# A change to a kernel

A Trainium2 kernel in raw Bass. Each change is traced through the code before it is run; then its result is given, and at the end why.

## The inputs

From the reference program:

~~~python
D_MODEL = 1024
BATCH = 1
SEQ = 512
DEPTH = 2
DEC_BATCH = 8
DEC_SEQ = 1
PAST_LEN = 1024
PAGE_SIZE = 128
DN_HEADS = 4
DN_DK = 128
DN_DV = 128
DN_CONV = 4
DN_CHUNK = 64
DA_HEADS = 4
DA_DH = 64
DA_DV = 2 * DA_DH
FFN_DIM = ((8 * D_MODEL // 3 + 127) // 128) * 128
PLE_DIM = 256
Q_BLOCK = 128
RMS_EPS = 1e-6
DN_QK = DN_HEADS * DN_DK
DN_V = DN_HEADS * DN_DV
DN_CONV_CH = 2 * DN_QK + DN_V
DA_QK = DA_HEADS * 2 * DA_DH
DA_V = DA_HEADS * DA_DV
IN_WIDTHS = (DN_CONV_CH, DN_V, DN_HEADS, DN_HEADS, DA_QK, DA_QK, DA_V, D_MODEL, D_MODEL)
D_IN = DN_CONV_CH + DN_V + 2 * DN_HEADS + 2 * DA_QK + DA_V + 2 * D_MODEL
kernel_name = "hybrid_deltanet_diffattn_macaron_step"
~~~

The reference program's inputs, by name, type and shape:

~~~text
x_prompt: float32 [1, 512, 1024]
x_sample: float32 [8, 1, 1024]
cache_k: float32 [2, 80, 128, 4, 128]
cache_v: float32 [2, 80, 128, 4, 128]
state_delta: float32 [2, 8, 4, 128, 128]
state_conv: float32 [2, 8, 3, 1536]
page_table: int32 [8, 8]
p_prompt: float32 [2, 1, 512, 256]
p_sample: float32 [2, 8, 1, 256]
norm_ffn1: float32 [2, 1024]
ffn1_w1: float32 [2, 1024, 2816]
ffn1_w3: float32 [2, 1024, 2816]
ffn1_w2: float32 [2, 2816, 1024]
norm_mix: float32 [2, 1024]
w_in: float32 [2, 1024, 5640]
dn_conv_w: float32 [2, 4, 1536]
dn_a_log: float32 [2, 4]
dn_dt_bias: float32 [2, 4]
dn_norm: float32 [2, 128]
da_lambda_q1: float32 [2, 64]
da_lambda_k1: float32 [2, 64]
da_lambda_q2: float32 [2, 64]
da_lambda_k2: float32 [2, 64]
da_norm: float32 [2, 128]
w_a: float32 [2, 512, 1024]
w_b: float32 [2, 512, 1024]
w_o: float32 [2, 1024, 1024]
norm_ffn2: float32 [2, 1024]
ffn2_w1: float32 [2, 1024, 2816]
ffn2_w3: float32 [2, 1024, 2816]
ffn2_w2: float32 [2, 2816, 1024]
norm_ple: float32 [2, 1024]
w_ple_gate: float32 [2, 1024, 1024]
w_ple: float32 [2, 256, 1024]
norm_final: float32 [1024]
~~~

## The kernel

This version passes the check below. Parts that the changes do not touch are left out, as marked.

~~~python
import math
from contextlib import ExitStack
import numpy as np
import concourse.bass as bass
from concourse import mybir
ALU = mybir.AluOpType
ACT = mybir.ActivationFunctionType
AXX = mybir.AxisListType.X
F32 = mybir.dt.float32
R32 = mybir.dt.float32r
I32 = mybir.dt.int32
P = 128
D = 1024
KD = D // P
SEQ = 512
# ... lines 16 to 21 stand in the diff
KF = FF // P
PLE = 256
# ... lines 24 to 35 left out
U_CONV, U_Z, U_Q, U_K, U_V, NU = 0, 12, 16, 20, 24, 28
SCALE = HD ** -0.5
NEG = -1.0e30
C_ID, C_ONE, C_SLOPE, C_LI, C_OML, C_EPS, C_FOLD, NCC = 0, 128, 256, 260, 262, 264, 266, 274
B_UP1, B_IN, B_GATE, B_O, B_UP2, B_PLE, NB = 0, 38, 52, 64, 68, 106, 112
# ... lines 41 to 43 left out
CH = 64
# ... lines 45 to 104 left out
class Track:
    def __init__(self, sem, steps, iters, bias):
        self.sem, self.steps, self.iters, self.bias, self.count = sem, steps, iters, bias, 0
    def at(self, step, layer, i=0):
        n = len(self.steps)
        return layer * (self.iters * n) + i * n + (self.bias + self.steps.index(step) + 1)
    def on(self, step, layer):
        self.count = self.count + 1
        assert self.at(step, layer) == self.bias + self.count, (step, layer, self.count)
        return self.sem
    def begin(self, layer, i=0):
        n = len(self.steps)
        return layer * (self.iters * n) + i * n + self.bias
def hybrid_trunk(nc, A, O):
    ctx = ExitStack()
    with ctx:
        base = [(nc.sbuf_base + 31) // 32 * 32]
        def at(name, shape, dt, offset):
            return nc.alloc_sbuf_tensor_at(name, shape, dt, offset=offset)
        def size(shape):
            return (int(np.prod(shape[1:])) * 4 + 31) // 32 * 32
        class Region:
            def __init__(self, start):
                self.at = start
            def sb(self, name, shape, dt=F32):
                t = at(name, shape, dt, self.at)
                self.at += size(shape)
                return t
        top = Region(base[0])
# ... lines 134 to 141 stand in the diff
        whi_at = top.at
        whi = sb("whi", [P, 2, 2048], R32)
        wlo_at = top.at
        wlo = sb("wlo", [P, 2, 2048], R32)
        CC = sb("CC", [P, NCC])
        R = sb("R", [P, T])
        acc = sb("acc", [P, T])
        par = sb("par", [P, G_LAM])
        gains, convw, bcast = par[:, G_GAIN:G_CONV], par[:, G_CONV:G_VEC], par[:, G_VEC:G_LAM]
        gda = sb("gda", [P, 1])
        nlam = sb("nlam", [P, 1])
# ... lines 153 to 167 stand in the diff
        U = mix.sb("U", [P, NU, T])
        cm_at = mix.at
# ... lines 170 to 196 left out
        wbg = s0.sb("wbg", [P, KD, 32])
        BA = s0.sb("BA", [P, T])
# ... lines 199 to 211 left out
        x0 = Region(raw_at)
# ... lines 213 to 218 left out
        S, Sd, vn = hr.sb("S", [P, 2, H, P]), hr.sb("Sd", [P, H, P]), hr.sb("vn", [P, 2, 2 * P])
# ... lines 220 to 223 left out
        Lx, Lb = (at(n, [P, SEQ], F32, tmp_at + 2048 * m) for m, n in enumerate(("Lx", "Lb")))
        Zx, Eb = (at(n, [P, SEQ], F32, tb_at + 2048 * m) for m, n in enumerate(("Zx", "Eb")))
        Es = at("Es", [P, PAST], F32, tmp_at)
        Osb = at("Osb", [P, SEQ], F32, scr_at + 13312)
        bias = [at(f"bias{n}", [P, SEQ], F32, o) for n, o in enumerate((h_at + 2 * T * 4, scr_at + 13312))]
        qz = at("qz", [P, NSEQ * 129], F32, pt_at)
        vtok = at("vtok", [P, 2, SEQ], F32, tb_at)
# ... lines 231 to 241 stand in the diff
        lpr = z.sb("lpr", [P, 4 * HD])
# ... lines 243 to 248 stand in the diff
        ident = CC[:, C_ID:C_ID + P]
        ones = CC[:, C_ONE:C_ONE + P]
        eps = CC[:, C_EPS:C_EPS + 1]
# ... lines 252 to 259 left out
        block_done = sem("block_done")
        half_done = sem("half_done")
        half_evac = sem("half_evac")
        evac = sem("evac")
        hh_ready = sem("hh_ready")
        h_ready = sem("h_ready")
        h_free = sem("h_free")
        ple_half, pg_ready, sg_ready, x_ready6 = (sem(n) for n in ("ple_half", "pg_ready", "sg_ready", "x_ready6"))
# ... lines 268 to 270 left out
        rt_ready = sem("rt_ready")
        a_done = sem("a_done")
        hl_done, hg_done = sem("hl_done"), sem("hg_done")
        ta_ready, silu_done = sem("ta_ready"), sem("silu_done")
        g_ready, gh_done, gl_done = sem("g_ready"), sem("gh_done"), sem("gl_done")
        outs = sem("outs")
        passed = {n: sem(f"passed_{n}") for n in ("sp", "pe", "dve", "act", "pool")}
        NORMS = 4
# ... lines 279 to 287 stand in the diff
        PAGES_HELD = [s * NPAGE + h * 4 + g for h in range(2) for s in range(NSEQ) if h or s > 3 for g in range(4)]
        VALUES = (1, 1, 1, 2, 1, 0, 1, 2, 1, 0, 1, 2, 0, 0, 0, 1, 1, 1)
# ... lines 290 to 304 left out
        t_dve = track("t_dve", "csam ba bt ax g kdx sexp sab")
        t_act = track("t_act", "csam w beta softplus decays asam")
        l_act = track("l_act", "sq0 sq1 rt0 rt1", 4)
# ... lines 308 to 336 left out
        n_act = track("n_act", " ".join(f"rt{k - 1} sq{k} yh{k - 1}" if k else "sq0" for k in range(8)) + " rt7 yh7")
# ... lines 338 to 348 left out
        def cache_pages(sp_, cache, L, t, known):
            s, half = (t % NSEQ, t // NSEQ) if t < 16 else ((t - 16) // 2, t % 2)
            for g in range(4):
                n = s * NPAGE + half * 4 + g
                pg = known[n] if n in known else page_index(sp_, n)
# ... lines 354 to 486 left out
        def rows(o):
# ... lines 488 to 492 left out
        TB, UB, WB = (4, 0), (5, 1), (7, 2)
# ... lines 494 to 500 stand in the diff
                    if each and k:
# ... lines 502 to 514 stand in the diff
            def banks_ready(L, u):
                pe.wait_ge(evac, L * NE + u + 1)
            def h_wait(L, nj):
                def wait(k):
                    pe.wait_ge(h_ready, L * NH + (FREE + KD * nj + k + 1))
# ... lines 520 to 531 stand in the diff
                    if m == 0:
                        if i % 8:
                            pe.wait_ge(half_evac, L * 16 + i)
                        else:
                            banks_ready(L, u)
                    elif i:
                        pe.wait_ge(evac, L * NE + u + FREE)
                    for k in range(KD):
                        o = k * 256 + m * P
# ... lines 541 to 550 stand in the diff
            def norm_sum(L, nj):
                if L == 0 and nj == 0:
# ... lines 553 to 559 stand in the diff
                    pe.wait_ge(first_lo, 1)
                elif k == KD // 2:
                    split_ready(0, 0)
                h_wait(0, 0)(k)
# ... lines 564 to 570 stand in the diff
            def ffn(L, nb, ub, nj, hid):
                first_pair(L, nb, ub, nj)
                with pe.Fori(1, KF // 2) as i:
                    for p in range(2):
                        block8(L, nb + 2 * i + p, ub + 2 * i + p, p, nj)
                with pe.Fori(0, KD // 2) as i:
                    for j in range(4):
                        m, hf = j // 2, j % 2
                        split_ready(L, nb + KF + 4 * i + j)
# ... lines 580 to 586 stand in the diff
                out = ps[part(b), where[0], where[1]]
                return nc.tensor.matmul(out, in_, CC[0:rows, C_ID:C_ID + rows], start=True, stop=True)
            for L in range(DEPTH):
                ffn(L, 0, 0, 0, 0)
                first_pair(L, 38, 30, 1)
                with pe.Fori(1, 3) as i:
                    for p in range(2):
                        block8(L, 38 + 2 * i + p, 30 + 2 * i + p, p, 1)
                def l2_sum(i, p):
                    pe.wait_ge(l_act.sem, l_act.at(f"sq{p}", L, i))
                    if i or p:
                        pe.wait_ge(l_act.sem, l_act.at("rt0", L, i) if p else l_act.at("rt1", L, i - 1))
# ... lines 599 to 606 stand in the diff
                pe.wait_ge(t_act.sem, t_act.at("w", L))
                pe.wait_ge(evac, L * NE + (37 + FREE))
# ... lines 609 to 616 stand in the diff
                    for b in range(2):
                        nc.tensor.matmul(ps[part(b), 6, n * 8:n * 8 + 8], BA[:, n * CH:(n + 1) * CH], CC[:, C_FOLD:C_FOLD + 2 * H],
                                         start=True, stop=True)
                nc.tensor.matmul(ps[0:NSEQ, 6, 64:72], BA[:, SEQ:T], CC[:, C_FOLD:C_FOLD + 2 * H], start=True, stop=True
                                 ).then_inc(t_pe.on("tok", L), 1)
# ... lines 622 to 626 left out
                pe.wait_ge(t_dve.sem, t_dve.at("g", L))
# ... lines 628 to 637 left out
                pe.wait_ge(t_dve.sem, t_dve.at("sexp", L))
                pe.wait_ge(t_dve.sem, t_dve.at("bt", L))
# ... lines 640 to 653 left out
                        pe.wait_ge(l_dve.sem, l_dve.at("n1", L, 3))
# ... lines 655 to 727 left out
                            pe.wait_ge(s_dve.sem, s_dve.at("cols", L))
# ... lines 729 to 755 left out
                        pe.wait_ge(q_dve.sem, q_dve.at("k0", L))
# ... lines 757 to 948 left out
                def head_sum(k):
                    pe.wait_ge(n_act.sem, n_act.at(f"sq{k}", L))
                    if k > 1:
                        pe.wait_ge(n_act.sem, n_act.at(f"rt{k - 2}", L))
# ... lines 953 to 960 stand in the diff
                    if j == 0:
# ... lines 962 to 965 left out
                pe.wait_ge(evac, L * NE + (52 + FREE))
                for t, (i, j) in enumerate(AB):
                    n = B_GATE + 8 + i
                    if j == 0:
                        split_ready(L, n)
# ... lines 971 to 979 stand in the diff
                stand(pe, "pe")
                for i in range(4):
# ... lines 982 to 988 stand in the diff
                        norm_sum(L, 3)
                for i in range(4):
                    split_ready(L, B_PLE + 2 + i)
                    banks_ready(L, 98 + i)
# ... lines 993 to 1003 stand in the diff
                    h, l = whi[:, 1, o:o + P], wlo[:, 1, o:o + P]
                    for n, (w, x) in enumerate(((h, Hh), (h, Hl), (l, Hh))):
                        last = nc.tensor.matmul(ps[:, 6 + c, 0:HT], w, x[:, k, c * HT:(c + 1) * HT],
# ... lines 1007 to 1015 left out
        def split_chunk_act(act, L, nj, m, par, ready):
            ready()
            act.wait_ge(h_ready, L * NH + KD * nj + m + 1)
            nc.scalar.activation(ta[:, par, :], Xc(m), ACT.Square).then_inc(sq_ready, 1)
            nc.scalar.activation(col(Hh, m), Xc(m), ACT.Copy, scale=gain(L, nj, m)).then_inc(hh_ready, 1)
        def split_chunk_dve(dve, L, nj, m, par):
            dve.drain()
            dve.wait_ge(sq_ready, L * NH + KD * nj + m + 1)
            nc.vector.tensor_tensor(acc[:, :], acc[:, :], ta[:, par, :], ALU.add).then_inc(acc_ready, 1)
            dve.wait_ge(hh_ready, L * NH + KD * nj + m + 1)
            nc.vector.scalar_tensor_tensor(out=col(Hl, m), in0=Xc(m), scalar=gain(L, nj, m), in1=col(Hh, m).bitcast(F32),
                                           op0=ALU.mult, op1=ALU.subtract).then_inc(h_ready, 1)
        def col(t, m):
            return t[:, bass.ds(m, 1), :].rearrange("p o t -> p (o t)")
        def Xc(m):
            return col(X, m)
# ... lines 1032 to 1036 left out
        def _(act):
            def A_(out, in_, func, **kw):
                return nc.scalar.activation(out, in_, func, **kw)
            def hi(L, n, p, i_half, cols=2048):
                act.wait_ge(block_done, L * NB + n + 1)
                act.wait_ge(raw_ready[p], L * (NB // 2 * 32) + i_half * 32 + 32)
# ... lines 1043 to 1049 stand in the diff
                with act.Fori(0, KF // 2) as i:
                    for p in range(2):
                        m = 2 * i + p
                        hi(L, nb + m + 2, p, i + (nb // 2 + 1))
                        act.wait_ge(ta_ready, L * 2 * KF + m + (hid * KF + 1))
                        A_(ta[:, p, :], ta[:, p, :], ACT.Silu).then_inc(silu_done, 1)
                        act.wait_ge(g_ready, L * 2 * KF + m + (hid * KF + 1))
                        A_(col(Gh, m), tb[:, p, :], ACT.Copy).then_inc(gh_done, 1)
# ... lines 1058 to 1063 left out
                if hid:
                    act.wait_ge(p_load, L * 16 + 16)
                    A_(PTh[:, :, :], PT[:, :, :], ACT.Copy).then_inc(p_act.sem, 1)
# ... lines 1067 to 1077 left out
            A_(whi[:, 0, 0:1024], raw[:, 0, 0:1024], ACT.Copy).then_inc(first_hi, 1)
# ... lines 1079 to 1093 left out
            for L in range(DEPTH):
# ... lines 1095 to 1102 left out
                act.wait_ge(t_dve.sem, t_dve.at("csam", L))
                A_(U[:, 0:NCONV, SEQ:T], csam[:, :, :], ACT.Silu).then_inc(t_act.on("csam", L), 1)
# ... lines 1105 to 1108 left out
                def l2_squares(i):
                    for p in range(2):
                        if i:
                            act.wait_ge(l_pe.sem, l_pe.at(f"sum{p}", L, i - 1))
                        A_(tb[:, p, :], U[:, i + 4 * p, :], ACT.Square).then_inc(l_act.sem, 1)
                def l2_root(i, p):
# ... lines 1115 to 1121 stand in the diff
                hi(L, 47, 1, 23)
                l2_root(0, 0)
# ... lines 1124 to 1126 left out
                act.wait_ge(t_dve.sem, t_dve.at("bt", L))
                A_(beta[:, :, :], bt[:, 0, :, :], ACT.Sigmoid).then_inc(t_act.on("beta", L), 1)
                act.wait_ge(t_dve.sem, t_dve.at("ax", L))
# ... lines 1130 to 1133 left out
                A_(sp[:, :, :], sp[:, :, :], ACT.Ln, bias=1.0).then_inc(t_act.on("softplus", L), 1)
# ... lines 1135 to 1142 left out
                act.wait_ge(t_dve.sem, t_dve.at("kdx", L))
# ... lines 1144 to 1155 left out
                        act.wait_ge(l_dve.sem, l_dve.at("n1", L, 3))
# ... lines 1157 to 1165 left out
                def first(G):
# ... lines 1167 to 1249 left out
                def head_square(k):
# ... lines 1251 to 1254 left out
                    A_(tb[:, k % 2, :], U[:, 8 + k if k < 4 else U_Q + k - 4, :], ACT.Square).then_inc(n_act.on(f"sq{k}", L), 1)
                    if k == 0:
                        for z in range(4):
                            A_(U[:, U_Z + z, :], U[:, U_Z + z, :], ACT.Silu)
                def head_root(k):
# ... lines 1260 to 1266 stand in the diff
                head_square(0)
                for j in range(8):
# ... lines 1269 to 1272 left out
                    act.wait_ge(evac, L * NE + (44 + j) + (FREE + 1))
# ... lines 1274 to 1276 left out
                for i in range(4):
                    hi(L, B_GATE + 10 + i, i % 2, 31 + i // 2)
                    act.wait_ge(g_dve.sem, g_dve.at(f"m{i}", L))
                    A_(Mh[:, 2 * i:2 * i + 2, :], sg[:, 0, 2 * i:2 * i + 2, :], ACT.Copy).then_inc(g_act.on(f"h{i}", L), 1)
# ... lines 1281 to 1286 left out
                for i in range(3):
                    if i < 2 or L + 1 < DEPTH:
                        hi(L, B_PLE + 4 + i, i % 2, B_PLE // 2 + 2 + i // 2)
                    act.wait_ge(evac, L * NE + (98 + i) + (FREE + 1))
                    A_(pg[:, i % 2, :, :], pg[:, i % 2, :, :], ACT.Sigmoid).then_inc(e_act.sem, 1)
                    act.wait_ge(e_dve.sem, e_dve.at("x", L, i))
                    for q in range(2):
                        A_(ta[:, q, :], Xc(2 * i + q), ACT.Square).then_inc(sq_ready, 1)
                def next_high(m):
                    if m < KD - 2:
                        act.wait_ge(h_free, L * (KD - 1) + m + 1)
# ... lines 1298 to 1396 left out
        def _(dve):
            V = nc.vector
            def TT(out, a_, b_, op):
                return V.tensor_tensor(out, a_, b_, op)
            def done(L, n):
                dve.wait_ge(block_done, L * NB + n + (FREE + 1))
# ... lines 1403 to 1421 stand in the diff
                        TT(tb[:, p, :], tb[:, p, :], ta[:, p, :], ALU.mult).then_inc(g_ready, 1)
                def down(i, last=False):
                    for p in range(2):
                        m = 2 * i + p
                        n = nb + KF + 4 * i + 2 * p
# ... lines 1427 to 1439 stand in the diff
                    dve.wait_ge(p_act.sem, p_act.at("hi", L))
                    TT(PTl[:, :, :], PT[:, :, :], PTh[:, :, :].bitcast(F32), ALU.subtract).then_inc(p_dve.sem, 1)
                down(KD // 2 - 1, last=True)
                if not hid:
# ... lines 1444 to 1451 stand in the diff
            TT(wlo[:, 0, 0:1024], raw[:, 0, 0:1024], whi[:, 0, 0:1024].bitcast(F32), ALU.subtract).then_inc(first_lo, 1)
            dve.wait_ge(par_load, 16)
            dve.wait_ge(hh_ready, 1)
            V.scalar_tensor_tensor(out=Hl[:, 0, :], in0=X[:, 0, :], scalar=gain(0, 0, 0), in1=Hh[:, 0, :].bitcast(F32),
                                   op0=ALU.mult, op1=ALU.subtract).then_inc(h_ready, 1)
            dve.wait_ge(hi_done, 1)
            TT(wlo[:, 0, 1024:2048], raw[:, 0, 1024:2048], whi[:, 0, 1024:2048].bitcast(F32), ALU.subtract).then_inc(split_done, 1)
            dve.drain()
            dve.wait_ge(sq_ready, 1)
            TT(acc[:, :], acc[:, :], ta[:, 0, :], ALU.add).then_inc(acc_ready, 1)
# ... lines 1462 to 1474 left out
            for L in range(DEPTH):
# ... lines 1476 to 1500 left out
                def low_u(i):
                    u = U_Q + 2 * i if i < 6 else U_Z + 2 * (i - 6)
                    for m in range(2):
                        if m:
# ... lines 1505 to 1511 stand in the diff
                    o = L * (CONV * NCONV) + j * NCONV
                    return convw[:, o:o + NCONV].unsqueeze(2).broadcast_to([P, NCONV, NSEQ])
                def l2_norms(i):
                    for p in range(2):
                        dve.wait_ge(l_act.sem, l_act.at(f"rt{p}", L, i))
                        V.reciprocal(ta[:, p, :], ta[:, p, :])
                        dve.drain()
                        V.scalar_tensor_tensor(out=U[:, i + 4 * p, :], in0=U[:, i + 4 * p, :], scalar=1.0 if p else P ** -0.5,
                                               in1=ta[:, p, :], op0=ALU.mult, op1=ALU.mult).then_inc(l_dve.sem, 1)
# ... lines 1521 to 1525 left out
                for j in range(3):
                    TT(ctmp[:, :, :], scin[:, :, j * NSEQ:(j + 1) * NSEQ], taps(j), ALU.mult)
                    dve.drain()
                    last = TT(csam[:, :, :], csam[:, :, :], ctmp[:, :, :], ALU.add)
                    if j < 2:
                        dve.drain()
                last.then_inc(t_dve.on("csam", L), 1)
# ... lines 1533 to 1539 stand in the diff
                    V.tensor_copy(bt[part(b), :, 0:4, :].rearrange("p k t (y a) -> p k (t y) a", a=2),
                                  ps[part(b), 6, b:64:2].rearrange("p (n k a) -> p k n a", k=2, a=2))
                V.tensor_copy(bt[0:NSEQ, :, 4, :], ps[0:NSEQ, 6, 64:72].rearrange("p (k h) -> p k h", k=2)).then_inc(t_dve.on("bt", L), 1)
                dve.drain()
                TT(ax[:, :, :], bt[:, 1, :, :], rowb(1), ALU.add).then_inc(t_dve.on("ax", L), 1)
# ... lines 1545 to 1551 left out
                V.scalar_tensor_tensor(out=gg[:, :, :], in0=gg[:, :, :], scalar=-1.0, in1=rowb(0), op0=ALU.mult, op1=ALU.mult
                                       ).then_inc(t_dve.on("g", L), 1)
# ... lines 1554 to 1561 left out
                TT(kdx[:, :, :], ps[:, 7, 16:32].rearrange("p (c h) -> p c h", h=H), gcs[:, :, :], ALU.subtract
                   ).then_inc(t_dve.on("kdx", L), 1)
# ... lines 1564 to 1678 left out
                def att_max(h, q):
# ... lines 1680 to 1687 left out
                    for m in range(2):
                        V.tensor_tensor_reduce(out=sc[:, q % 2, m, 0:n], in0=bias[h % 2][:, SEQ - n:SEQ], in1=ps[:, 4 + m, 0:n],
                                               scale=1.0, scalar=NEG, op0=ALU.add, op1=ALU.max, accum_out=mx[:, q % 2, m:m + 1])
# ... lines 1691 to 1707 left out
                def scan_state(n):
                    dve.wait_ge(d_pe.sem, d_pe.at(f"ds{n}", L))
                    ds = ps[:, 1:3, 0:256].rearrange("p r (a c) -> p r a c", a=2)
# ... lines 1711 to 1808 left out
                def gate_half(j, m):
                    if m:
# ... lines 1811 to 1817 stand in the diff
                    dve.wait_ge(n_act.sem, n_act.at(f"rt{k}", L))
                    V.reciprocal(ta[:, k % 2, :], ta[:, k % 2, :])
                    dve.drain()
                    last = V.scalar_tensor_tensor(out=y, in0=y, scalar=gains[:, 72 + L:73 + L] if k < 4 else gda[:, 0:1],
                                                  in1=ta[:, k % 2, :], op0=ALU.mult, op1=ALU.mult)
# ... lines 1823 to 1826 left out
                def head_low(k):
                    y = U[:, 8 + k if k < 4 else U_Q + k - 4, :]
                    dve.wait_ge(n_act.sem, n_act.at(f"yh{k}", L))
                    TT(Yl[:, k, :], y, Yh[:, k, :].bitcast(F32), ALU.subtract).then_inc(n_dve.on(f"yl{k}", L), 1)
# ... lines 1831 to 1838 left out
                for t, (i, j) in enumerate(AB):
                    if j:
# ... lines 1841 to 1850 stand in the diff
                        x = sg[:, 0, 2 * i:2 * i + 2, :]
                        TT(x, x, sg[:, 1, 2 * i:2 * i + 2, :], ALU.add).then_inc(g_dve.on(f"m{i}", L), 1)
                        lo(L, B_GATE + 10 + i, i % 2)
# ... lines 1854 to 1864 stand in the diff
                        split_chunk_dve(dve, L, 2, 2 * i + q, q)
                norm_rec(L, 2)
                ffn(L, B_UP2, 64, 2, 1)
                for i in range(4):
                    if i % 2:
# ... lines 1870 to 1877 stand in the diff
                norm_rec(L, 3)
                def low(m):
                    dve.wait_ge(hh_ready, L * NH + KD * 4 + m + 1)
                    V.scalar_tensor_tensor(out=Hl[:, m, :], in0=X[:, m, :], scalar=gain(L, 4, m), in1=Hh[:, m, :].bitcast(F32),
                                           op0=ALU.mult, op1=ALU.subtract).then_inc(h_ready, 1)
                def square_sum(m):
                    dve.wait_ge(sq_ready, L * NH + KD * 4 + m + 1)
                    TT(acc[:, :], acc[:, :], ta[:, m % 2, :], ALU.add).then_inc(acc_ready, 1)
# ... lines 1886 to 1893 stand in the diff
                    dve.wait_ge(e_act.sem, e_act.at("s", L, i))
                    TT(pg[:, i % 2, :, :], pg[:, i % 2, :, :], pu[:, 2 * i:2 * i + 2, :], ALU.mult)
                    dve.drain()
                    TT(X[:, 2 * i:2 * i + 2, :], X[:, 2 * i:2 * i + 2, :], pg[:, i % 2, :, :], ALU.add).then_inc(e_dve.sem, 1)
                    dve.drain()
# ... lines 1899 to 1905 stand in the diff
                TT(pg[:, 1, 0, :], pg[:, 1, 0, :], pu[:, 6, :], ALU.mult)
                dve.drain()
                TT(X[:, 6, :], X[:, 6, :], pg[:, 1, 0, :], ALU.add).then_inc(x_ready6, 1)
                if L + 1 == DEPTH:
                    square_sum(6)
# ... lines 1911 to 1917 stand in the diff
                    dve.wait_ge(e_act.sem, e_act.at("s", L, 3))
                    TT(pg[:, 1, 1, :], pg[:, 1, 1, :], pu[:, 7, :], ALU.mult)
                    dve.drain()
                    TT(X[:, 7, :], X[:, 7, :], pg[:, 1, 1, :], ALU.add).then_inc(e_dve.sem, 1)
                    low(4)
                    low(5)
# ... lines 1924 to 1928 left out
            for c in range(2):
                t = slice(c * HT, (c + 1) * HT)
                dve.wait_ge(half_product, c + 1)
                TT(pg[:, 1, 1, t], ps[:, 6 + c, 0:HT], R[:, t], ALU.mult).then_inc(half_evac2, 1)
# ... lines 1933 to 1935 left out
                TT(X[:, KD - 1, t], X[:, KD - 1, t], pg[:, 1, 1, t], ALU.add).then_inc(half_x, 1)
# ... lines 1937 to 1958 left out
def layout(a):
# ... lines 1960 to 1966 left out
    both = np.stack([a["dn_a_log"], a["dn_dt_bias"]])
    halves = np.repeat(both.reshape(2, DEPTH, 1, H // 2, 2).repeat(8, 2).reshape(2 * DEPTH, 16, 2).transpose(2, 0, 1), CH, 0)
# ... lines 1969 to 2016 left out
~~~

## The check

Each version is built for the chip and then run in the instruction-level simulator with its race detector on. The run must end, and the outputs must be finite and agree with the reference within bounds. A version can fail by a data race, a semaphore race, a deadlock, NaN or inf, wrong values, a read of memory that it has not written, or a refusal by the build. The simulator fills memory that was never written with NaN and refuses most reads of bytes that still belong to an earlier tile.

## Change 1, to the kernel above

~~~diff
--- before.py
+++ after.py
@@ -16,6 +16,9 @@
 NSEQ = 8
 T = SEQ + NSEQ
 HT = T // 2
+N0 = 240
+BANK = 512
+AT = BANK - N0
 DEPTH = 2
 H = 4
 FF = 2816
@@ -134,8 +137,8 @@
         sb = top.sb
         X = sb("X", [P, KD, T])
         h_at = top.at
-        Hh = sb("Hh", [P, KD, T], R32)
-        Hl = sb("Hl", [P, KD, T], R32)
+        Hs = sb("Hs", [P, 2 * KD, T], R32)
+        Hh, Hl = Hs[:, 0:KD, :], Hs[:, KD:2 * KD, :]
         ring_at = top.at
         raw_at = top.at
         raw = sb("raw", [P, 2, 2048])
@@ -153,15 +156,15 @@
         pages = sb("pages", [1, NSEQ * NPAGE], I32)
         pt_at = top.at
         PT = sb("PT", [P, 2, T])
-        PTl = at("PTl", [P, 2, T], R32, top.at - size([P, 2, T]))
         tmp_at = top.at
         ta = sb("ta", [P, 2, T])
         tb_at = top.at
         tb = sb("tb", [P, 2, T])
-        PTh = at("PTh", [P, 2, T], R32, top.at - size([P, 2, T]))
+        PTs = at("PTs", [P, 6, T], R32, pt_at)
+        PTl, PTh = PTs[:, 0:2, :], PTs[:, 4:6, :]
         g_at = top.at
-        Gh = sb("Gh", [P, KF, T], R32)
-        Gl = sb("Gl", [P, KF, T], R32)
+        Gs = sb("Gs", [P, 2 * KF, T], R32)
+        Gh, Gl = Gs[:, 0:KF, :], Gs[:, KF:2 * KF, :]
         assert top.at <= nc.sbuf_usable_end, (top.at, nc.sbuf_usable_end)
         end = nc.sbuf_usable_end
         mix = Region(g_at)
@@ -231,11 +234,11 @@
         bkm = at("bkm", [16, 4, P], F32, g_at + (8 + 3) * T * 4)
         Uz = at("Uz", [16, H, P], F32, g_at + (8 + 2) * T * 4)
         kb = [at(f"kb{n}", [P, 4, SEQ], F32, o) for n, o in enumerate((whi_at, wlo_at, whi_at + 8192, wlo_at + 8192))]
-        Yh = at("Yh", [P, KD, T], R32, g_at)
-        Yl = at("Yl", [P, KD, T], R32, g_at + U_K * T * 4)
-        Mh = at("Mh", [P, KD, T], R32, g_at + 8 * T * 4)
+        YMs = at("YMs", [P, NU + KD, T], R32, g_at)
+        Yh, Yl = YMs[:, 0:KD, :], YMs[:, U_K:U_K + KD, :]
+        Mh, Ml = YMs[:, KD:2 * KD, :], YMs[:, NU:NU + KD, :]
         sg = at("sg", [P, 2, KD, T], F32, cm_at)
-        Ml = at("Ml", [P, KD, T], R32, cm_at)
+        assert cm_at == g_at + NU * T * 4
         assert cm_at + 2 * KD * T * 4 <= end
         z = Region(g_at)
         lrow = z.sb("lrow", [P, 8 * HD])
@@ -243,6 +246,7 @@
         lsum = z.sb("lsum", [P, 4])
         pg = at("pg", [P, 2, 2, T], F32, g_at)
         pu = at("pu", [P, KD, T], F32, g_at + 4 * T * 4)
+        pf = at("pf", [P, 2, N0], F32, g_at + 12 * T * 4)
         yr = Region(g_at)
         yT = yr.sb("yT", [P, KD, T])
         ps = ctx.enter_context(nc.psum_tensor("ps", [P, 8, 512], F32))
@@ -279,9 +283,11 @@
         def stand(eng, name):
             eng.sem_inc(passed[name], 1)
         def pair(b):
-            return ps[:, b:b + 2, 0:HT]
-        def halves(t):
-            return t.rearrange("p (a c) -> p a c", a=2)
+            return ps[:, b:b + 2, :].rearrange("p a c -> p (a c)")[:, AT:AT + T]
+        def cut(b, c, rows=slice(0, P)):
+            return ps[rows, b + c, 0 if c else AT:T - N0 if c else BANK]
+        def tok(c):
+            return slice(N0, T) if c else slice(0, N0)
         def track(name, steps, iters=1, bias=0):
             return Track(sem(name), steps.split(), iters, bias)
         levels = range(1, LV)
@@ -494,7 +500,33 @@
         AB = [(2 * g + i, j) for g in range(2) for j in range(2) for i in range(2)]
         @block.tensor
         def _(pe):
-            def product(slot, cols, ks, ms, rh, rl, bank, starts=True, stops=True, before=None, k0=0, at=0, done=block_done, each=None):
+            def five(h, l, x, bank, start, stop):
+                xs, hk, lk = x
+                low, n1 = abs(lk - hk), T - N0
+                first, top_ = min(hk, lk), AT - N0 if hk < lk else AT
+                def both():
+                    return nc.tensor.matmul(ps[:, bank, AT - N0:BANK].rearrange("p (a c) -> p a c", a=2), h,
+                                            xs[:, first:first + low + 1:low, 0:N0], start=start, stop=stop)
+                if start:
+                    last = both()
+                nc.tensor.matmul(ps[:, bank + 1, 0:n1], h, xs[:, hk, N0:T], start=start, stop=False)
+                nc.tensor.matmul(ps[:, bank + 1, 0:n1], h, xs[:, lk, N0:T], start=False, stop=False)
+                nc.tensor.matmul(ps[:, bank, top_:top_ + N0], l, xs[:, hk, 0:N0], start=False, stop=False)
+                last = nc.tensor.matmul(ps[:, bank + 1, 0:n1], l, xs[:, hk, N0:T], start=False, stop=stop)
+                if not start:
+                    last = both()
+                return last
+            def Hx(k):
+                return Hs, k, KD + k
+            def Gx(k):
+                return Gs, k, KF + k
+            def Yx(k):
+                return YMs, k, U_K + k
+            def Mx(k):
+                return YMs, KD + k, NU + k
+            def PTx(k):
+                return PTs, 4 + k, k
+            def product(slot, cols, ks, ms, rx, bank, starts=True, stops=True, before=None, k0=0, at=0, done=block_done, each=None):
                 for k in range(ks):
                     if before:
                         before(k)
@@ -502,13 +534,8 @@
                         last.then_inc(each, 1)
                     for m in range(ms):
                         o = at + k * cols + m * P
-                        h, l = whi[:, slot, o:o + P], wlo[:, slot, o:o + P]
-                        for n, (w, x) in enumerate(((h, rh), (h, rl), (l, rh))):
-                            for c in range(2):
-                                last = nc.tensor.matmul(ps[:, bank + 2 * m + c, 0:HT], w,
-                                                        x[:, k0 + k, c * HT:(c + 1) * HT],
-                                                        start=starts and k == 0 and n == 0,
-                                                        stop=stops and k == ks - 1 and n == 2)
+                        last = five(whi[:, slot, o:o + P], wlo[:, slot, o:o + P], rx(k0 + k), bank + 2 * m,
+                                    starts and k == 0, stops and k == ks - 1)
                 last.then_inc(done, 1)
             def split_ready(L, n):
                 pe.wait_ge(split_done, L * NB + n + (FREE + 1))
@@ -520,12 +547,12 @@
                     if k == KD - 1:
                         norm_sum(L, nj)
                 return wait
-            def block8(L, n, u, p, nj, k=KD, rh=Hh, rl=Hl, before=None, k0=0):
+            def block8(L, n, u, p, nj, rx=Hx, before=None, k0=0):
                 split_ready(L, n)
                 banks_ready(L, u)
                 if p == 1 and nj is not None:
                     pe.wait_ge(rt_ready, L * NORMS + (nj + 1))
-                product(p, 256, k, 2, rh, rl, 4 * p, before=before, k0=k0)
+                product(p, 256, KD, 2, rx, 4 * p, before=before, k0=k0)
             def block_low(L, n, u, i, mid=None):
                 split_ready(L, n)
                 for m in range(2):
@@ -541,10 +568,7 @@
                         h, l = whi[:, n % 2, o:o + P], wlo[:, n % 2, o:o + P]
                         if n == B_GATE and m == 0:
                             pe.wait_ge(hl_done, L * KD + k + 1)
-                        for t, (w, x) in enumerate(((h, Hh), (h, Hl), (l, Hh))):
-                            for c in range(2):
-                                last = nc.tensor.matmul(ps[:, 2 * m + c, 0:HT], w, x[:, k, c * HT:(c + 1) * HT],
-                                                        start=k == 0 and t == 0, stop=k == KD - 1 and t == 2)
+                        last = five(h, l, Hx(k), 2 * m, k == 0, k == KD - 1)
                     last.then_inc(block_done if m else half_done, 1)
                     if m == 0 and mid:
                         mid()
@@ -553,7 +577,7 @@
                     pe.wait_ge(loads, 16)
                 pe.wait_ge(acc_ready, L * NH + KD * (nj + 1))
                 for c in range(2):
-                    last = nc.tensor.matmul(ps[:, 6 + c, 0:HT], ones, acc[:, c * HT:(c + 1) * HT], start=True, stop=True)
+                    last = nc.tensor.matmul(cut(6, c), ones, acc[:, tok(c)], start=True, stop=True)
                 last.then_inc(sum_ready, 1)
             def begin(k):
                 if k == 0:
@@ -564,7 +588,7 @@
             def first_pair(L, n, u, nj):
                 if L == 0 and n == 0:
                     banks_ready(L, u)
-                    product(0, 256, KD, 2, Hh, Hl, 0, before=begin)
+                    product(0, 256, KD, 2, Hx, 0, before=begin)
                 else:
                     block8(L, n, u, 0, nj, before=h_wait(L, nj))
                 block8(L, n + 1, u + 1, 1, nj)
@@ -580,7 +604,7 @@
                         if hf == 0:
                             banks_ready(L, ub + KF + 2 * i + m)
                         pe.wait_ge(gl_done, L * 2 * KF + (hid * KF + 11 * (hf + 1) + FREE))
-                        product(hf, P, 11, 1, Gh, Gl, 4 * m, starts=hf == 0, stops=hf == 1, k0=11 * hf)
+                        product(hf, P, 11, 1, Gx, 4 * m, starts=hf == 0, stops=hf == 1, k0=11 * hf)
             def tr(out, in_, rows=P):
                 return nc.tensor.transpose(out, in_, CC[0:rows, C_ID:C_ID + rows])
             def turned(b, where, in_, rows=P):
@@ -599,8 +623,7 @@
                     else:
                         pe.wait_ge(t_dve.sem, t_dve.at("ba", L))
                     for c in range(2):
-                        last = nc.tensor.matmul(ps[:, 4 + c, 0:HT], ones, tb[:, p, c * HT:(c + 1) * HT],
-                                                start=True, stop=True)
+                        last = nc.tensor.matmul(cut(4, c), ones, tb[:, p, tok(c)], start=True, stop=True)
                     last.then_inc(l_pe.sem, 1)
                 block_low(L, 44, 36, 0)
                 block_low(L, 45, 37, 1)
@@ -609,8 +632,8 @@
                 for k in range(KD // 4):
                     for c in range(2):
                         for g in range(4):
-                            last = nc.tensor.matmul(ps[32 * g:32 * g + 32, 4 + c, 0:HT], wbg[:, 4 * k + g, :],
-                                                    X[:, 4 * k + g, c * HT:(c + 1) * HT], start=k == 0, stop=k == KD // 4 - 1)
+                            last = nc.tensor.matmul(cut(4, c, slice(32 * g, 32 * g + 32)), wbg[:, 4 * k + g, :],
+                                                    X[:, 4 * k + g, tok(c)], start=k == 0, stop=k == KD // 4 - 1)
                 last.then_inc(t_pe.on("ba", L), 1)
                 block_low(L, 46, 38, 2, mid=lambda: l2_sum(0, 0))
                 for n in range(8):
@@ -953,8 +976,7 @@
                     else:
                         pe.wait_ge(a_act.sem, a_act.at("out3", L))
                     for c in range(2):
-                        last = nc.tensor.matmul(ps[:, 4 + 2 * (k % 2) + c, 0:HT], ones, tb[:, k % 2, c * HT:(c + 1) * HT],
-                                                start=True, stop=True)
+                        last = nc.tensor.matmul(cut(4 + 2 * (k % 2), c), ones, tb[:, k % 2, tok(c)], start=True, stop=True)
                     last.then_inc(n_pe.on(f"sum{k}", L), 1)
                 def gate_mid(j):
                     head_sum(j)
@@ -971,9 +993,9 @@
                     elif i == 0:
                         pe.wait_ge(n_dve.sem, n_dve.at("yl7", L))
                     banks_ready(L, 52 + t)
-                    product(n % 2, 256, 4, 2, Yh, Yl, 4 * (t % 2), k0=4 * j, at=1024 * j, done=block_done if j else a_done)
+                    product(n % 2, 256, 4, 2, Yx, 4 * (t % 2), k0=4 * j, at=1024 * j, done=block_done if j else a_done)
                 for i in range(4):
-                    block8(L, B_O + i, 60 + i, i % 2, None, rh=Mh, rl=Ml,
+                    block8(L, B_O + i, 60 + i, i % 2, None, rx=Mx,
                            before=(lambda k: pe.wait_ge(g_dve.sem, g_dve.at(f"l{k // 2}", L))) if i == 0 else None)
                 ffn(L, B_UP2, 64, 2, 1)
                 pe.wait_ge(p_dve.sem, p_dve.at("lo", L))
@@ -982,7 +1004,7 @@
                     if i % 2 == 0:
                         split_ready(L, B_PLE + i // 2)
                     banks_ready(L, 94 + i)
-                    product(i // 2, 512, 2, 2, PTh, PTl, 4 * (i % 2), at=256 * (i % 2), done=block_done if i % 2 else a_done)
+                    product(i // 2, 512, 2, 2, PTx, 4 * (i % 2), at=256 * (i % 2), done=block_done if i % 2 else a_done)
                 def ple_sum(k):
                     if k == 5:
                         banks_ready(L, 99)
@@ -993,11 +1015,11 @@
                     if i == 1:
                         pe.wait_ge(rt_ready, L * NORMS + 4)
                     if i < 3:
-                        product(i % 2, 256, KD, 2, Hh, Hl, 4 * (i % 2), before=None if i else ple_sum)
+                        product(i % 2, 256, KD, 2, Hx, 4 * (i % 2), before=None if i else ple_sum)
                     else:
-                        product(1, 256, KD, 1, Hh, Hl, 4, done=ple_half)
+                        product(1, 256, KD, 1, Hx, 4, done=ple_half)
                         if L + 1 < DEPTH:
-                            product(1, 256, KD, 1, Hh, Hl, 6, at=P, each=h_free)
+                            product(1, 256, KD, 1, Hx, 6, at=P, each=h_free)
             for c in range(2):
                 for k in range(KD):
                     o = k * 256 + P
@@ -1043,7 +1065,7 @@
                 A_(whi[:, p, 0:cols], raw[:, p, 0:cols], ACT.Copy).then_inc(hi_done, 1)
             def norm_root(L, nj):
                 act.wait_ge(sum_ready, L * NORMS + (nj + 1))
-                A_(halves(R[:, :]), pair(6), ACT.Sqrt, scale=1.0 / D, bias=eps).then_inc(rt_ready, 1)
+                A_(R[:, :], pair(6), ACT.Sqrt, scale=1.0 / D, bias=eps).then_inc(rt_ready, 1)
             def x_ready(L, u):
                 return lambda: act.wait_ge(evac, L * NE + u + (FREE + 1))
             def ffn(L, nb, ub, nj, hid):
@@ -1115,7 +1137,7 @@
                     act.wait_ge(l_pe.sem, l_pe.at(f"sum{p}", L, i))
                     if i:
                         act.wait_ge(l_dve.sem, l_dve.at(f"n{p}", L, i - 1))
-                    A_(halves(ta[:, p, :]), pair(4), ACT.Sqrt, bias=eps).then_inc(l_act.sem, 1)
+                    A_(ta[:, p, :], pair(4), ACT.Sqrt, bias=eps).then_inc(l_act.sem, 1)
                 act.drain()
                 l2_squares(0)
                 hi(L, 46, 0, 23)
@@ -1260,7 +1282,7 @@
                     act.wait_ge(n_pe.sem, n_pe.at(f"sum{k}", L))
                     if k > 1:
                         act.wait_ge(n_dve.sem, n_dve.at(f"y{k - 2}", L))
-                    A_(halves(ta[:, k % 2, :]), pair(4 + 2 * (k % 2)), ACT.Sqrt, scale=1.0 / P, bias=eps).then_inc(n_act.on(f"rt{k}", L), 1)
+                    A_(ta[:, k % 2, :], pair(4 + 2 * (k % 2)), ACT.Sqrt, scale=1.0 / P, bias=eps).then_inc(n_act.on(f"rt{k}", L), 1)
                 def head_high(k):
                     act.wait_ge(n_dve.sem, n_dve.at(f"y{k}", L))
                     A_(Yh[:, k, :], U[:, 8 + k if k < 4 else U_Q + k - 4, :], ACT.Copy).then_inc(n_act.on(f"yh{k}", L), 1)
@@ -1403,19 +1425,28 @@
             def lo(L, n, p, cols=2048):
                 dve.wait_ge(hi_done, L * NB + n + 1)
                 TT(wlo[:, p, 0:cols], raw[:, p, 0:cols], whi[:, p, 0:cols].bitcast(F32), ALU.subtract).then_inc(split_done, 1)
+            low_parts = acc[:, 0:2 * N0].rearrange("p (a c) -> p a c", a=2)
+            def fold(b, n=1, by=low_parts):
+                x = ps[:, b:b + 2 * n:2, AT:BANK]
+                V.tensor_copy(by[:, 0:n, :], ps[:, b:b + 2 * n:2, AT - N0:AT])
+                dve.drain()
+                TT(x, x, by[:, 0:n, :], ALU.add)
+                dve.drain()
             def norm_rec(L, nj):
                 dve.wait_ge(rt_ready, L * NORMS + (nj + 1))
                 V.reciprocal(R[:, :], R[:, :])
-                V.memset(acc[:, :], 0.0)
+                if nj == 3:
+                    V.memset(acc[:, :], 0.0)
                 dve.drain()
             def ffn(L, nb, ub, nj, hid):
                 with dve.Fori(0, KF // 2) as i:
                     for p in range(2):
                         m = 2 * i + p
                         done(L, nb + m)
+                        fold(4 * p, 2)
                         dve.wait_ge(gl_done, L * 2 * KF + m + (hid * KF + 1))
-                        TT(halves(ta[:, p, :]), pair(4 * p), halves(R[:, :]), ALU.mult).then_inc(ta_ready, 1)
-                        TT(halves(tb[:, p, :]), pair(4 * p + 2), halves(R[:, :]), ALU.mult).then_inc(evac, 1)
+                        TT(ta[:, p, :], pair(4 * p), R[:, :], ALU.mult).then_inc(ta_ready, 1)
+                        TT(tb[:, p, :], pair(4 * p + 2), R[:, :], ALU.mult).then_inc(evac, 1)
                         lo(L, nb + m + 2, p, cols=2048)
                         dve.drain()
                         dve.wait_ge(silu_done, L * 2 * KF + m + (hid * KF + 1))
@@ -1427,13 +1458,17 @@
                         cols = (1024 if hid else 2048) if last and p else 11 * P
                         lo(L, n + 2, 0, cols)
                         done(L, n + 1)
-                        V.scalar_tensor_tensor(out=halves(Xc(m)), in0=pair(4 * p), scalar=0.5, in1=halves(Xc(m)),
+                        x0 = X[:, bass.ds(m, 1), 0:N0].rearrange("p o t -> p (o t)")
+                        V.scalar_tensor_tensor(out=x0, in0=ps[:, 4 * p, AT - N0:AT], scalar=0.5, in1=x0, op0=ALU.mult, op1=ALU.add)
+                        dve.drain()
+                        V.scalar_tensor_tensor(out=Xc(m), in0=pair(4 * p), scalar=0.5, in1=Xc(m),
                                                op0=ALU.mult, op1=ALU.add).then_inc(evac, 1)
                         if not (last and p):
                             lo(L, n + 3, 1, cols)
                         split_chunk_dve(dve, L, nj + 1, m, p)
                         if last and p:
                             lo(L, n + 3, 1, cols)
+                V.memset(acc[:, :], 0.0)
                 with dve.Fori(0, KD // 2 - 1) as i:
                     down(i)
                 if hid:
@@ -1444,8 +1479,9 @@
                     norm_rec(L, nj + 1)
             def to_u(L, n, c, p):
                 done(L, n)
+                fold(4 * p, 2)
                 for q in range(2):
-                    last = TT(halves(col(U, c + q)), pair(4 * p + 2 * q), halves(R[:, :]), ALU.mult)
+                    last = TT(col(U, c + q), pair(4 * p + 2 * q), R[:, :], ALU.mult)
                 last.then_inc(evac, 1)
             V.memset(acc[:, :], 0.0)
             dve.wait_ge(first_hi, 1)
@@ -1505,7 +1541,8 @@
                             done(L, 44 + i)
                         else:
                             dve.wait_ge(half_done, L * 16 + (i + 1))
-                        TT(halves(U[:, u + m, :]), pair(2 * m), halves(R[:, :]), ALU.mult).then_inc(evac if m else half_evac, 1)
+                        fold(2 * m)
+                        TT(U[:, u + m, :], pair(2 * m), R[:, :], ALU.mult).then_inc(evac if m else half_evac, 1)
                 def rowb(o):
                     return bcast[:, 2 + (DEPTH * o + L) * NV:2 + (DEPTH * o + L + 1) * NV].rearrange("p (t h) -> p t h", h=H)
                 def taps(j):
@@ -1533,7 +1570,7 @@
                 V.memset(bt[:, :, :, :], 0.0)
                 low_u(1)
                 dve.wait_ge(t_pe.sem, t_pe.at("ba", L))
-                TT(halves(BA[:, :]), ps[:, 4:6, 0:HT], halves(R[:, :]), ALU.mult).then_inc(t_dve.on("ba", L), 1)
+                TT(BA[:, :], pair(4), R[:, :], ALU.mult).then_inc(t_dve.on("ba", L), 1)
                 low_u(2)
                 dve.wait_ge(t_pe.sem, t_pe.at("tok", L))
                 for b in range(2):
@@ -1811,7 +1848,8 @@
                         done(L, B_GATE + j)
                     else:
                         dve.wait_ge(half_done, L * 16 + (9 + j))
-                    TT(halves(sg[:, j % 2, 2 * (j // 2) + m, :]), pair(2 * m), halves(R[:, :]), ALU.mult
+                    fold(2 * m)
+                    TT(sg[:, j % 2, 2 * (j // 2) + m, :], pair(2 * m), R[:, :], ALU.mult
                        ).then_inc(evac if m else half_evac, 1)
                 def head_norm(k):
                     y = U[:, 8 + k if k < 4 else U_Q + k - 4, :]
@@ -1841,10 +1879,11 @@
                         done(L, B_GATE + 8 + i)
                     else:
                         dve.wait_ge(a_done, L * 6 + (i + 1))
+                    fold(4 * (t % 2), 2)
                     dve.wait_ge(g_act.sem, g_act.at(f"s{2 * i + j}", L))
                     for q in range(2):
                         x = sg[:, j, 2 * i + q, :]
-                        last = TT(halves(x), pair(4 * (t % 2) + 2 * q), halves(x), ALU.mult)
+                        last = TT(x, pair(4 * (t % 2) + 2 * q), x, ALU.mult)
                     last.then_inc(evac, 1)
                     if j:
                         dve.drain()
@@ -1854,11 +1893,16 @@
                         dve.wait_ge(g_act.sem, g_act.at(f"h{i}", L))
                         TT(Ml[:, 2 * i:2 * i + 2, :], x, Mh[:, 2 * i:2 * i + 2, :].bitcast(F32), ALU.subtract
                            ).then_inc(g_dve.on(f"l{i}", L), 1)
+                V.memset(acc[:, :], 0.0)
                 for i in range(4):
                     done(L, B_O + i)
                     for q in range(2):
+                        x0 = X[:, 2 * i + q, 0:N0]
+                        TT(x0, ps[:, 4 * (i % 2) + 2 * q, AT - N0:AT], x0, ALU.add)
+                    dve.drain()
+                    for q in range(2):
                         m = 2 * i + q
-                        last = TT(halves(Xc(m)), pair(4 * (i % 2) + 2 * q), halves(Xc(m)), ALU.add)
+                        last = TT(Xc(m), pair(4 * (i % 2) + 2 * q), Xc(m), ALU.add)
                     last.then_inc(evac, 1)
                     lo(L, B_O + 2 + i, i % 2)
                     for q in range(2):
@@ -1870,8 +1914,9 @@
                         done(L, B_PLE + i // 2)
                     else:
                         dve.wait_ge(a_done, L * 6 + 5 + i // 2)
+                    fold(4 * (i % 2), 2, pf)
                     for q in range(2):
-                        last = V.tensor_copy(halves(pu[:, 2 * i + q, :]), pair(4 * (i % 2) + 2 * q))
+                        last = V.tensor_copy(pu[:, 2 * i + q, :], pair(4 * (i % 2) + 2 * q))
                     last.then_inc(evac, 1)
                     if i % 2:
                         lo(L, B_PLE + 2 + i // 2, i // 2)
@@ -1886,8 +1931,9 @@
                     dve.drain()
                 for i in range(3):
                     done(L, B_PLE + 2 + i)
+                    fold(4 * (i % 2), 2, pf)
                     for q in range(2):
-                        last = TT(halves(pg[:, i % 2, q, :]), pair(4 * (i % 2) + 2 * q), halves(R[:, :]), ALU.mult)
+                        last = TT(pg[:, i % 2, q, :], pair(4 * (i % 2) + 2 * q), R[:, :], ALU.mult)
                     last.then_inc(evac, 1)
                     if i < 2 or L + 1 < DEPTH:
                         lo(L, B_PLE + 4 + i, i % 2)
@@ -1899,7 +1945,8 @@
                     for q in range(2):
                         square_sum(2 * i + q)
                 dve.wait_ge(ple_half, L + 1)
-                TT(halves(pg[:, 1, 0, :]), pair(4), halves(R[:, :]), ALU.mult).then_inc(pg_ready, 1)
+                fold(4, by=pf)
+                TT(pg[:, 1, 0, :], pair(4), R[:, :], ALU.mult).then_inc(pg_ready, 1)
                 if L + 1 < DEPTH:
                     low(0)
                 dve.wait_ge(sg_ready, L + 1)
@@ -1911,7 +1958,8 @@
                 else:
                     low(1)
                     done(L, B_PLE + 5)
-                    TT(halves(pg[:, 1, 1, :]), pair(6), halves(R[:, :]), ALU.mult).then_inc(evac, 1)
+                    fold(6, by=pf)
+                    TT(pg[:, 1, 1, :], pair(6), R[:, :], ALU.mult).then_inc(evac, 1)
                     low(2)
                     square_sum(6)
                     low(3)
~~~

### Trace

1. Inventory, in diff order.
- Constants: N0=240, BANK=512, AT=272.
- Hs, PTs, Gs and YMs replace hi/lo pairs; pf is new at g_at+12*T*4.
- `pair` becomes flat columns 272..791 over banks b, b+1; `cut` and `tok` are new; `halves` goes.
- PE: `five` replaces six matmuls in `product`, `block_low` and their callers. norm_sum, l2_sum, "ba" and head_sum write through `cut`.
- ACT: three Sqrt reads use `pair`.
- DVE: `fold` is new, with acc or pf as scratch. The acc memset moves out of norm_rec except at nj==3. Every evacuation of a `five` result changes form, and x0 adds are new. No semaphore count changes.

2. Addresses. A row of T is 2080 B. KD rows are 16640 B = 520*32, two rows are 4160 B = 130*32, 22 rows are 45760 B = 1430*32. No padding sits between old pairs, so Hs rows 0..7 and 8..15 are the old Hh and Hl, and Gs likewise. In PTs, rows 0-1 are PT, 2-3 ta, 4-5 tb, so PTl=0:2 and PTh=4:6 are the old places. YMs rows 0..7, 20..27, 8..15 and 28..35 match Yh, Yl, Mh, Ml. U is first in mix, 28*2080=58240=1820*32, so the new assert on cm_at holds. YMs ends at row 36, inside the asserted 44. No space is added.

3. Does `five` compute the three products? In Hx(k), hk=k, lk=8+k, low=8, and the slice k:k+9:8 gives rows k and k+8. `both` sends h*hi to columns 32..271 and h*lo to 272..511, 480 columns in one bank. l*hi goes to top_=32, columns 32..271. Bank+1 gets all three terms in columns 0..279. The sum of the two ranges is complete. For PTx, hk=4+k > lk=k: lo lands low, hi lands at 272, and top_=272; the sum is again complete. The largest step is 22*520=11440 elements, below the 16-bit step bound.

4. Do the accumulate bits work? At k=0 `both` goes first with start=True, clearing the bank and writing all 480 columns. The later l matmul has start=False and adds on set bits. Bank+1 starts with its own first matmul. A second start into an open bank on the same quadrants would destroy the partial sum, as the Trainium skill's PSUM page warns. Here each bank has exactly one per group: hf=1 in the down product has starts=False. On the last k, `both` carries stop over both ranges and the l matmul of bank+1 carries its stop. No call has ks=1, so the start case never needs to stop the group.

5. Does `last` mark completion? At k>0 it is the final `both`; matmuls complete in program order on TensorE (the skill's TensorE page). For `each=h_free`, `last` at the top of trip k is the last read of row k-1 in both Hh and Hl. Closed.

6. Sums through `cut`. For c=0, bank b columns 272..511 take tokens 0..239; for c=1, bank b+1 columns 0..279 take tokens 240..519. pair(6) reads 272..791 of a 1024-wide view, the same 520 tokens. "ba" writes four quadrants, each with its own start at k=0. None of these results is folded, and none has a low part. norm_sum still touches banks 6,7 after the DVE evacuations: for nj=3 through `banks_ready(L, 99)` in `ple_sum`, otherwise through acc_ready, which follows them in program order.

7. `fold` legality. tensor_copy reads PSUM columns 32..271 into SBUF fp32. The TT has one PSUM input, one SBUF input and fp32 PSUM output, so the one-PSUM-input rule holds. fold(4*p, 2) with p=1 takes banks 4 and 6; fold(2*m) takes one bank. Is copy-then-add ordered? `dve.drain()` stands between them and again before `pair` is read. It comes after done, half_done, a_done or ple_half and before evac, half_evac or pg_ready, so PE is not on those banks.

8. Is every `five` result folded? ffn up, to_u, low_u, gate_half, AB, PLE values, the three PLE gates, bank 4 and bank 6: yes. ffn down instead adds 0.5*low into x0, drains, then adds 0.5*pair. B_O adds two x0 parts, drains, then adds both pairs. Neither counts a term twice. The closing chunk keeps `ps[:, 6 + c, 0:HT]` on both PE and DVE, self-consistent.

9. Does the scratch spoil acc, the running sum of squares? nj=0: initial memset, sums, norm_sum, then norm_rec; up-loop folds overwrite acc, and `V.memset(acc[:, :], 0.0)` precedes `down`. nj=1 sums then start from zero, with the drain in split_chunk_dve between. to_u, low_u, gate and AB folds dirty acc, and the memset before the B_O loop restores it, with a drain before the first acc add. nj=2: the B_UP2 up folds dirty it, and the memset before down restores it. nj=3: folds before norm_rec(L,3) use pf, so the sum PE may still read stays. norm_rec(L,3) clears it for nj=4, and all later PLE folds use pf. No hole.

10. Does a fold write acc while PE reads it? norm_sum increments sum_ready, ACT waits it and increments rt_ready, and norm_rec waits rt_ready. The call of norm_rec for nj=0 lies in left-out lines; the printed `norm_rec(L, 2)` and `norm_rec(L, nj + 1)` stand before their next folds.

11. pf: pg takes rows 0..3, pu 4..11, pf 1920 B in row 12. Gh row 12 was read by PE in the down products, issued before the PLE products whose a_done DVE waits; matmul order closes it. The next writer of Gh row 12 is ACT after a g_ready that DVE posts later. Cleared by `dve.wait_ge(a_done, L * 6 + 5 + i // 2)`.

12. Strided operand spans. `both` names rows k and k+low only, yet rows between may be written meanwhile: ACT writes Mh rows 8..15 while PE reads YMs rows k and 20+k. The bytes are disjoint, so no real conflict exists. Waits for the low parts: begin waits first_lo and h_ready, the gate waits hl_done per k, and B_O waits l{k//2} in `before`; all precede `five`.

13. Other build points. fp32r outputs are 240, 280 or 480 columns, each within one bank. `X[:, bass.ds(m, 1), 0:N0].rearrange("p o t -> p (o t)")` merges a dimension of size one with a partial row; the address is well defined, and how the builder merges it is not printed. Hh and Hl as slices still take `col` and bitcast. Printed callers of block8 and product all use the new arguments, and no printed `halves(...)` call remains.

14. Weighing. No fault was reached. The riskiest new access is acc as fold scratch, closed by the memsets before down and before B_O and by the pf variant around nj=3. The residue is builder handling of the strided and partial-row views. The forecast is that the version passes.

Verdict before the run: it passes the check (chance of passing: 83 in 100).

### Result

The version passed the check. It also gave the right result on a Trainium2 chip.

## Why change 1 passed

A near version failed with a data race:

~~~text
RaceCondition: Single-core race (core 0)
WRITE(part2_66) without proper synchronization with prior op READ(csam_109) which is Activation instruction #140, but this WRITE is only synchronized with Activation instructions through #137.
Prior Instruction I-14402 : ACT Activation wait:S[t_dve]>=1 out=[dt.float32@U_67_set+512:[[14560, 128], [520, 12], [1, 8]]] in=[dt.float32@csam_109_set:[[96, 128], [1, 96]], 0, 1, 0] func=ActivationFunctionType.Silu  update:S[t_act]++1
Current Instruction I-16730 : DVE TensorCopy wait:S[half_done]>=2 out=[dt.float32@part2_66_set:[[480, 128], [1, 240]]] in=[dt.float32@ps_set+32:[[4096, 128], [1, 240]]] 
~~~

From that version to this one:

~~~diff
--- before.py
+++ after.py
@@ -166,5 +166,4 @@
         Gs = sb("Gs", [P, 2 * KF, T], R32)
         Gh, Gl = Gs[:, 0:KF, :], Gs[:, KF:2 * KF, :]
-        part2 = sb("part2", [P, 2, N0])
         assert top.at <= nc.sbuf_usable_end, (top.at, nc.sbuf_usable_end)
         end = nc.sbuf_usable_end
@@ -248,4 +247,5 @@
         pg = at("pg", [P, 2, 2, T], F32, g_at)
         pu = at("pu", [P, KD, T], F32, g_at + 4 * T * 4)
+        pf = at("pf", [P, 2, N0], F32, g_at + 12 * T * 4)
         yr = Region(g_at)
         yT = yr.sb("yT", [P, KD, T])
@@ -1426,14 +1426,16 @@
                 dve.wait_ge(hi_done, L * NB + n + 1)
                 TT(wlo[:, p, 0:cols], raw[:, p, 0:cols], whi[:, p, 0:cols].bitcast(F32), ALU.subtract).then_inc(split_done, 1)
-            def fold(b, n=1):
+            low_parts = acc[:, 0:2 * N0].rearrange("p (a c) -> p a c", a=2)
+            def fold(b, n=1, by=low_parts):
                 x = ps[:, b:b + 2 * n:2, AT:BANK]
-                V.tensor_copy(part2[:, 0:n, :], ps[:, b:b + 2 * n:2, AT - N0:AT])
+                V.tensor_copy(by[:, 0:n, :], ps[:, b:b + 2 * n:2, AT - N0:AT])
                 dve.drain()
-                TT(x, x, part2[:, 0:n, :], ALU.add)
+                TT(x, x, by[:, 0:n, :], ALU.add)
                 dve.drain()
             def norm_rec(L, nj):
                 dve.wait_ge(rt_ready, L * NORMS + (nj + 1))
                 V.reciprocal(R[:, :], R[:, :])
-                V.memset(acc[:, :], 0.0)
+                if nj == 3:
+                    V.memset(acc[:, :], 0.0)
                 dve.drain()
             def ffn(L, nb, ub, nj, hid):
@@ -1467,4 +1469,5 @@
                         if last and p:
                             lo(L, n + 3, 1, cols)
+                V.memset(acc[:, :], 0.0)
                 with dve.Fori(0, KD // 2 - 1) as i:
                     down(i)
@@ -1891,4 +1894,5 @@
                         TT(Ml[:, 2 * i:2 * i + 2, :], x, Mh[:, 2 * i:2 * i + 2, :].bitcast(F32), ALU.subtract
                            ).then_inc(g_dve.on(f"l{i}", L), 1)
+                V.memset(acc[:, :], 0.0)
                 for i in range(4):
                     done(L, B_O + i)
@@ -1911,5 +1915,5 @@
                     else:
                         dve.wait_ge(a_done, L * 6 + 5 + i // 2)
-                    fold(4 * (i % 2), 2)
+                    fold(4 * (i % 2), 2, pf)
                     for q in range(2):
                         last = V.tensor_copy(pu[:, 2 * i + q, :], pair(4 * (i % 2) + 2 * q))
@@ -1928,5 +1932,5 @@
                 for i in range(3):
                     done(L, B_PLE + 2 + i)
-                    fold(4 * (i % 2), 2)
+                    fold(4 * (i % 2), 2, pf)
                     for q in range(2):
                         last = TT(pg[:, i % 2, q, :], pair(4 * (i % 2) + 2 * q), R[:, :], ALU.mult)
@@ -1942,5 +1946,5 @@
                         square_sum(2 * i + q)
                 dve.wait_ge(ple_half, L + 1)
-                fold(4)
+                fold(4, by=pf)
                 TT(pg[:, 1, 0, :], pair(4), R[:, :], ALU.mult).then_inc(pg_ready, 1)
                 if L + 1 < DEPTH:
@@ -1955,5 +1959,5 @@
                     low(1)
                     done(L, B_PLE + 5)
-                    fold(6)
+                    fold(6, by=pf)
                     TT(pg[:, 1, 1, :], pair(6), R[:, :], ALU.mult).then_inc(evac, 1)
                     low(2)
~~~

The delicate point is the scratch that `fold` writes from DVE. Here it is `acc[:, 0:2 * N0]`, 480 of acc's 520 columns, placed in `top` ahead of `g_at`, so the `mix` overlay starting at `g_at` does not cover it. ACT's Silu on `csam` therefore touches other bytes.

The near version put `part2` after Gs, at `g_at` + 44*2080 = `g_at` + 91520. `mix` also starts at `g_at`, and the race message pairs a write of `part2_66` with a read of `csam_109`, so the two share bytes there. The write waits only `half_done`>=2, which is `low_u(1)`, m=0. The read is the Silu that DVE itself released through `t_dve`>=1. Nothing makes DVE wait for that read: the message says it is synchronized with Activation only through #137, and the read is #140.

Using acc brings its own duty, since it holds the running square sum. `V.memset(acc[:, :], 0.0)` before the `down` loop and before the B_O loop restores zero. `norm_rec` still clears it at `nj == 3`, and the value, gate and last PLE folds use `pf`, in Gh row 12, which is dead by then. The deciding rule comes from the message: when one engine writes aliased SBUF bytes that another engine reads or writes, the two need proper synchronization between them, such as a wait.

The trace in hindsight. Steps 9 to 11 decided it: the acc lifetime across the norms, the PE read of acc ahead of a fold, and the bytes under `pf` were each followed to a line. The trace did not ask where acc lies relative to the `mix` overlay, which is what the near version got wrong.

Step 13 is false in "fp32r outputs are 240, 280 or 480 columns": the closing chunk still writes `ps[:, 6 + c, 0:HT]`, 260 columns, also within one bank.

Step 10 rested on a left-out line, the `norm_rec` call for nj=0. Step 13 left the builder's handling of the partial-row view open; the pass settles that it builds, and settles the strided hi/lo operand too.

To carry over. When a change adds scratch that one engine writes throughout a kernel with overlaid regions, compare its byte range with every overlay live at each call. If it borrows an accumulator instead, check that a clear lies between the last borrowing and the next sum.
